# A change to a kernel

A Trainium2 kernel in Tile. Each change is traced through the code before it is run; then its result is given, and at the end why.

## The inputs

From the reference program:

~~~python
D_MODEL = 1024
BATCH = 1
SEQ = 256
DEPTH = 2
GRID_W = 64
CTX_LEN = 256
NORM_EPS = 1e-6
ML_WIDTH = D_MODEL
ML_HEADS = 4
ML_HD = ML_WIDTH // ML_HEADS
ML_CHUNK = 64
ML_M_INIT = -1e30
LRU_WIDTH = D_MODEL
LRU_BLOCKS = 16
LRU_BD = LRU_WIDTH // LRU_BLOCKS
LRU_CONV = 4
LRU_C = 8.0
RW_WIDTH = D_MODEL
RW_HD = 64
RW_HEADS = RW_WIDTH // RW_HD
RW_DECAY_RANK = 64
RW_ICLR_RANK = 64
RW_GATE_RANK = 128
RW_DECAY_SCALE = math.exp(-0.5)
RW_LN_EPS = 64e-5
FFN_HIDDEN = -(-8 * D_MODEL // (3 * 256)) * 256
N_BRANCHES = 3
RW_SPLITS = (RW_WIDTH, RW_WIDTH, RW_WIDTH, 2 * RW_DECAY_RANK, 2 * RW_ICLR_RANK, RW_GATE_RANK)
RW_SEG = 3 * RW_WIDTH + 2 * RW_DECAY_RANK + 2 * RW_ICLR_RANK + RW_GATE_RANK
IN_NAMES = ('ml_q', 'ml_k', 'ml_v', 'ml_o', 'ml_i', 'ml_f', 'lru_x', 'lru_gate', 'rw', 'merge')
IN_SPLITS = (ML_WIDTH, ML_WIDTH, ML_WIDTH, ML_WIDTH, 2 * ML_HEADS, 2 * ML_HEADS, LRU_WIDTH, LRU_WIDTH, RW_SEG, N_BRANCHES * D_MODEL)
IN_WIDTH = sum(IN_SPLITS)
~~~

The reference program's inputs, by name, type and shape:

~~~text
x: float32 [1, 256, 1024]
c: float32 [1, 1024]
ctx: float32 [1, 256, 1024]
c_ctx: float32 [1024]
w_mod: float32 [2, 1024, 6144]
b_mod: float32 [2, 6144]
norm1_w: float32 [2, 1024]
norm2_w: float32 [2, 1024]
w_in: float32 [2, 1024, 12688]
ml_ig_b: float32 [2, 2, 4]
ml_fg_b: float32 [2, 2, 4]
ml_norm_w: float32 [2, 1024]
lru_conv_w: float32 [2, 4, 1024]
lru_conv_b: float32 [2, 1024]
lru_gr_w: float32 [2, 2, 16, 64, 64]
lru_gr_b: float32 [2, 2, 1024]
lru_gi_w: float32 [2, 2, 16, 64, 64]
lru_gi_b: float32 [2, 2, 1024]
lru_lambda: float32 [2, 2, 1024]
rw_mu: float32 [2, 3456]
rw_decay0: float32 [2, 2, 1024]
rw_decay_up: float32 [2, 2, 64, 1024]
rw_iclr0: float32 [2, 2, 1024]
rw_iclr_up: float32 [2, 2, 64, 1024]
rw_gate_up: float32 [2, 128, 1024]
rw_k_k: float32 [2, 1024]
rw_k_a: float32 [2, 1024]
rw_r_k: float32 [2, 1024]
rw_ln_w: float32 [2, 1024]
rw_ln_b: float32 [2, 1024]
out_ml: float32 [2, 1024, 1024]
out_lru: float32 [2, 1024, 1024]
out_rw: float32 [2, 1024, 1024]
w_out: float32 [2, 1024, 1024]
w_ffn_in: float32 [2, 1024, 5632]
w_ffn_out: float32 [2, 2816, 1024]
final_norm_w: float32 [1024]
~~~

## The kernel

This version passes the check below. Parts that the changes do not touch are left out, as marked.

~~~python
import math
from contextlib import ExitStack
import numpy as np
import concourse.bacc as bacc
import concourse.bass as bass
import concourse.tile as tile
from concourse import mybir
from concourse.bass_utils import run_bass_kernel_spmd
F32 = mybir.dt.float32
F32R = mybir.dt.float32r
AF = mybir.ActivationFunctionType
ALU = mybir.AluOpType
# ... lines 13 to 15 left out
L = 2
D = 1024
KC = 8
S = 256
T = 512
# ... lines 21 to 24 left out
MLH = 4
CH = 32
NCH = T // CH
DSC = math.exp(-0.5)
TICK = 3413.0
DML = 4000
COLS = [4800, 4800]
# ... lines 32 to 40 stand in the diff
JW = 4
JD = 6
HK = [2, 4]
MG = [[0, 0], [0, 0]]
# ... lines 45 to 47 left out
WX = 14
ST = 1
# ... lines 50 to 57 stand in the diff
    ("k_k", 8), ("k_a", 8), ("r_k", 8), ("ln_w", 8), ("ln_b", 8), ("ml_norm", 8),
    ("ifb", 2),
# ... lines 60 to 81 left out
NBLK = len(B_IN)
# ... lines 83 to 105 left out
    sm = np.ones((128, S), np.float32)
# ... lines 107 to 123 left out
    vecs = np.zeros((L, 128, NVEC), np.float32)
# ... lines 125 to 127 left out
    wA = np.empty((L, NBLK, 128, 1024), np.float32)
# ... lines 129 to 189 left out
class KB:
    def __init__(self, tc, es, A):
        self.tc, self.nc, self.A, self.es = tc, tc.nc, A, es
        self.sd = "left"
        self.cst = self.pool("cst", 1)
        self.pw = self.pool("pw", 2)
        self.ps = self.pool("ps", 2, space=PSUM)
        self.dr = self.pool("dr", 2, space=DRAM)
        nc = self.nc
        c = self.cst.tile([128, NCST], F32, name="cst")
        nc.scalar.dma_start(out=c, in_=A["cst"])
        self.c = {n: c[:, o:o + k] for n, (o, k) in COFF.items()}
        self.ident = self.c["ident"]
        self.cost, self.cols, self.done = 0.0, 0.0, set()
        self.wx, self.nraw = None, 0
        self.now, self.free, self.locks = 0.0, {"V": 0.0, "S": 0.0}, set()
        self.one = self.cst.tile([128, 1], F32, name="one")
# ... lines 207 to 209 left out
    def pool(self, name, bufs, es=None, **kw):
        return (es or self.es).enter_context(self.tc.tile_pool(name=name, bufs=bufs, **{**({} if "space" in kw else {"reuse_waits": "tile"}), **kw}))
    def psum(self, tag, shape, bufs=None):
        return self.ps.tile(shape, F32, name=tag, tag=tag, bufs=bufs)
    def mm(self, n=T):
        return self.psum("mm", [128, n], 2)
    def sm(self, shape):
        return self.psum("sm", shape, 2)
# ... lines 218 to 224 left out
    def mmul(self, out, lhsT, rhs, start=True, stop=True, quads=False):
        self.nc.tensor.matmul(out, lhsT, rhs, start=start, stop=stop)
        m, n = 1, 1
        for v in lhsT.shape[1:]:
            m *= v
# ... lines 230 to 236 stand in the diff
            c = 10 + 0.5 * n
# ... lines 238 to 244 stand in the diff
        r = ("pe", self.cost + sw, self.cols)
# ... lines 246 to 262 stand in the diff
        eng = mybir.EngineType
        with self.tc.manual_schedule(engines={eng.PE, eng.SP, eng.DVE, eng.Activation, eng.Pool}):
            i = None
            while live:
                if i is None:
# ... lines 268 to 274 stand in the diff
                        tick += TICK
                        slow, count = (1.0 if count > THR else 2.0), 0.0
                    while recent and recent[0][0] < self.now - TICK:
                        recent.pop(0)
                    light = [x for x in ready if x[3]]
                    if light:
                        i = light[0]
                    elif fill in ready:
                        if sum(c for _, c in recent) < cols + (HYS if burst else -HYS):
                            i = fill
                        burst = i is fill
# ... lines 286 to 317 stand in the diff
                    i[2] = v[0]
                i = None
    def split(self, hi, lo, x):
# ... lines 321 to 325 left out
    def rawtile(self):
        self.nraw += 1
        if self.wx is not None and self.nraw % (self.wxn + 2) >= 2:
            return self.wx.tile([128, 1024], F32, name="wx", tag="wx", bufs=self.wxn)
        return self.pw.tile([128, 1024], F32, name="wraw", tag="wraw", bufs=2)
    def more(self, es, n):
        self.wx, self.wxn = self.pool("wx", n, es, side=self.sd), n
        self.nraw = -1
        es.callback(lambda: setattr(self, "wx", None))
    def wraw(self, src, n=1024):
        raw = self.rawtile()
        self.nc.sync.dma_start(out=raw[:, 0:n], in_=src)
        return raw
    def wpart(self, raw, i, n=512, pool=None):
        if pool is None:
            hi, lo = (self.pw.tile([128, 512], F32R, name=x, tag=x, bufs=3) for x in ("whi", "wlo"))
        else:
            hi, lo = (pool.tile([128, 512], F32R, name=x, bufs=4) for x in ("vhi", "vlo"))
        self.split(hi[:, 0:n], lo[:, 0:n], raw[:, 512 * i:512 * i + n])
        return [x.rearrange("p (k c) -> p k c", c=128) for x in (hi, lo)]
    def wload(self, src, n=1024):
        raw = self.wraw(src, n)
# ... lines 348 to 351 left out
    def gemm(self, ps, w, a, t0=0, n=T, start=True, stop=True, koff=0, nk=KC):
# ... lines 353 to 359 left out
    def gemm2(self, pss, blocks, a, t0=0, hooks=None, pool=None, mid=None, raws=None):
# ... lines 361 to 386 left out
    def products(self, jobs, h):
        raw = [self.wraw(self.A["wA"][j[0]]) for j in jobs[:2]]
        w = {}
        self.stores = []
        def part(n, i, first=False):
            hi, lo = (self.pw.tile([128, 512], F32R, name=x, tag=x, bufs=3) for x in ("whi", "wlo"))
# ... lines 393 to 402 stand in the diff
            if store:
                self.stores.append(store)
# ... lines 405 to 411 stand in the diff
            ps = self.mm()
            for k in range(KC):
                if k % 4 == 0:
                    yield ("until", ("w", w_id, 2 * n + k // 4))
                for i, (x, y) in enumerate(((0, 1), (0, 0), (1, 0))):
# ... lines 417 to 429 stand in the diff
    def params(self, l):
        nc = self.nc
        v = self.cst.tile([128, NVEC], F32, name="vecs", tag="vecs", bufs=1)
        nc.scalar.dma_start(out=v, in_=self.A["vecs"][l])
# ... lines 434 to 441 left out
        self.hka, self.omka, self.hnw = d[:, 86:94], d[:, 94:102], d[:, 102:110]
# ... lines 443 to 454 left out
    def rw_pools(self, es):
        self.re = self.pool("re", 1, es, side=self.sd)
        self.rl = self.pool("rl", 1, es, side=self.sd)
    def shifted(self, ps, j, ns, out):
        nc = self.nc
# ... lines 460 to 469 stand in the diff
        return self.pw.tile([128, T], F32, name="stage", tag="stage", bufs=SB)
    def low_gemm(self, l, h, hooks=None, mid=None, raws=None):
        ps = self.two()
        pss = [ps[:, 0], ps[:, 1]]
        self.gemm2(pss, [(l, BLK[n]) for n in ("dd", "ad")], h, hooks=hooks, mid=mid, raws=raws)
        return pss
    def rw_low(self, l, pss):
        nc = self.nc
        V, SC = nc.vector, nc.scalar
        re, rl = self.re, self.rl
        self.low = {}
        for i, n in enumerate(("dd", "ad")):
            x, xd = (re.tile([128, T], F32, name=t, tag=t) for t in (("kap", "th"), ("bp", "ah"))[i])
# ... lines 483 to 489 stand in the diff
            self.low[n] = []
            for d, (a, b) in enumerate(((x, xd), (xd, x))):
# ... lines 492 to 502 stand in the diff
        def take(ps):
# ... lines 504 to 516 stand in the diff
    def rw_gate(self, l, t0):
        nc = self.nc
        self.gate = self.dr.tile([128, KC, T], F32, name="gate")
        yield ("until", ("gd", l))
# ... lines 521 to 547 stand in the diff
        pd = self.pd[q] = self.dr.tile([128, 3, 2, T], F32, name="pd", bufs=4)
        def job(j, i, n, m, ts):
            def take(ps):
                x = self.stage()
                yield from self.shifted(ps[:, ts:], m, (T - ts) // S, x[:, ts:])
# ... lines 553 to 561 left out
    def rw_prep(self, l, u, ctx_out):
        nc = self.nc
        V, G, SC = nc.vector, nc.gpsimd, nc.scalar
        rl, re = self.rl, self.re
        q, s = u // 2, u % 2
        yo = bool(s or ctx_out)
# ... lines 568 to 570 left out
        yield ("until", ("load", l, u))
        if u > 2:
            yield ("until", ("chain", l, u - 3))
        k, r, v, w = self.loaded.pop(u)
        kap = re.tile([128, 2, S], F32, name="kap")
# ... lines 576 to 592 stand in the diff
            for d in range(2):
                c = slice(256 * m + 128 * d, 256 * m + 128 * d + 128)
                self.mmul(ps[:, d], w[0][:, c], x[d][:, ts], True, False)
                self.mmul(ps[:, d], w[1][:, c], x[d][:, ts], False, True)
            return ps
        def wtanh(j, zw):
            p = 2 * q + j
# ... lines 600 to 664 stand in the diff
                        for hd in range(2):
                            R, o = slice(64 * hd, 64 * hd + 64), 64 * (hd ^ j)
                            self.mmul(pss[j][o:o + 64, c, 0:n], bks[j][R, d, c], kr[R, j, d, c, 0:n], quads=True)
                    yield self.took(0.0)
# ... lines 669 to 675 stand in the diff
                    b = 64 * x + 32 - 32 * j
                    nc.sync.dma_start(out=sc1[x, j].rearrange("q s t -> s q t"), in_=Am[b:b + 32, j, :, :, 0:32].rearrange("p d c t -> p (d c) t"))
# ... lines 678 to 717 stand in the diff
            if not j:
                w = self.rw_aux(l, 2 * q + 1)
            bk = yield from rows(j, x)
            bks.append(bk)
# ... lines 722 to 780 stand in the diff
        self.nc.sync.dma_start(out=x, in_=self.A["aux"][l, p])
        return x
    def rw_load(self, l, ctx_out):
        nc, re = self.nc, self.re
# ... lines 785 to 802 left out
    def rw_solve(self, l, u, Am, sc1):
        nc, G, re = self.nc, self.nc.gpsimd, self.re
        if u:
            yield ("until", ("solve", l, u - 1))
        yield ("wait", DMW)
        N = re.tile([64, 32, 32], F32, name="N")
        nc.sync.dma_start(out=N, in_=sc1.rearrange("x h q s t -> (x h q) s t"))
        yield ("wait", DML)
        et = re.tile([64, 256], F32, name="et")
        for i in range(1, 31):
# ... lines 813 to 821 stand in the diff
        nc.sync.dma_start(out=sc2.rearrange("x h q s t -> (x h q) s t"), in_=N)
        yield ("wait", DML)
        for hd in range(2):
# ... lines 825 to 831 stand in the diff
        V, G, SC = nc.vector, nc.gpsimd, nc.scalar
        rl, re = self.rl, self.re
        yield ("until", ("prep", l, n))
        yield ("until", ("solve", l, n))
        u = self.unit.pop(n)
        yo = bool(n % 2 or ctx_out)
# ... lines 838 to 841 left out
        kr, Am, bkT, PL, UV = (u[x] for x in ("kr", "Am", "bkT", "PL", "UV"))
        Sp = self.state if s else None
        yo = bool(s or ctx_out)
        HJ = [(hd, j) for hd in range(2) for j in range(2)]
        R = [slice(64 * hd, 64 * hd + 64) for hd in range(2)]
        def X(hd, j):
            return R[hd ^ j]
        def U(hd, j):
            b = 64 * (hd ^ j) + 32 - 32 * j
            return slice(b, b + 32)
        def Q(hd, j):
            return slice(64 * hd + 32 * j, 64 * hd + 32 * j + 32)
        Y = rl.tile([128, 8, 64], F32, name="Y", bufs=2) if yo else None
        def tokens(i):
            x = self.psum("xy", [128, 2, 64], 1)
            one = i == 0 and Sp is None
            for d in range(2):
# ... lines 859 to 865 stand in the diff
        for i in range(8):
            last = s == 1 and i == 7
            y = None
            if Sp is not None:
                for d in range(2):
                    for hd, j in HJ:
                        self.mmul(x[U(hd, j), d], kr[R[hd], j, d, i, 0:32], Sp[R[hd], j, d], start=False, stop=d == 1)
# ... lines 873 to 883 stand in the diff
                self.locks.add("sc")
                y = self.psum("sc", [128, 2, 64], 1)
                if Sp is not None:
                    for d in range(2):
# ... lines 888 to 894 stand in the diff
                for hd, j in HJ:
                    self.mmul(us[U(hd, j), j, d], Am[U(hd, j), j, d, i, 0:32], xs[U(hd, j), d])
            yield self.took()
# ... lines 898 to 936 stand in the diff
        self.state = Sp
        self.done.add(("chain", l, n))
        if yo:
            yield ("spawn", self.rw_tail(l, n, Y, u["bv"], emit))
    def rw_tail(self, l, u, Y, bv, emit):
        nc = self.nc
        V, G, SC = nc.vector, nc.gpsimd, nc.scalar
        re = self.rl
        q, s = u // 2, u % 2
# ... lines 946 to 968 stand in the diff
        for c in range(8):
            for hd in range(2):
                R = slice(64 * hd, 64 * hd + 64)
                self.mmul(yt[R, :, 32 * c:32 * c + 32], Y[:, c], self.ident[:, R])
        yield self.took()
# ... lines 974 to 985 stand in the diff
        nc = self.nc
        c = self.cst.tile([128, KC, 2], F32, name="cT")
        nc.sync.dma_start(out=c, in_=self.A["cT"])
# ... lines 989 to 992 left out
        return self.cst.tile([128, NMOD, 2], F32, name="modv", tag="modv", bufs=2)
# ... lines 994 to 1025 left out
    def norm_sum(self, x, k, t0, t1=T, pool=None, eng=None):
# ... lines 1027 to 1037 left out
    def norm_root(self, t0, t1=T):
        for _ in self.norm_steps(t0, t1):
            pass
    def norm_steps(self, t0, t1=T):
        nc = self.nc
        V, G = nc.vector, nc.gpsimd
# ... lines 1044 to 1052 left out
        G.tensor_tensor(out=r[:, b0:b1], in0=r[:, b0:b1], in1=self.mhalf.broadcast_to([128, b1 - b0]), op=ALU.pow)
# ... lines 1054 to 1057 left out
    def norm(self, x, t0, t1, new, scale, shift, hh, hl, perm=False, ks=range(KC)):
        nc = self.nc
        V, G, SC = nc.vector, nc.gpsimd, nc.scalar
# ... lines 1061 to 1089 left out
    def spill(self, t0, out, func=None, scale=1.0):
        def take(ps):
            x = self.stage()
            if func is not None or scale != 1.0:
# ... lines 1094 to 1100 stand in the diff
        def take(ps):
            x = self.stage()
            self.nc.scalar.activation(out=x[:, t0:], in_=ps[:, t0:], func=func, scale=scale)
# ... lines 1104 to 1109 left out
        V = nc.vector
# ... lines 1111 to 1117 left out
        V.tensor_tensor(out=z, in0=e, in1=den, op=ALU.mult)
        V.tensor_tensor(out=z2, in0=z, in1=z, op=ALU.mult)
# ... lines 1120 to 1123 left out
        V.tensor_tensor(out=acc, in0=acc, in1=z, op=ALU.mult)
        V.tensor_scalar(e, lam, -1.0, 0.0, ALU.mult, ALU.max)
        V.scalar_tensor_tensor(out=acc, in0=acc, scalar=2.0, in1=e, op0=ALU.mult, op1=ALU.add)
# ... lines 1127 to 1130 left out
        V, G, SC = nc.vector, nc.gpsimd, nc.scalar
        l1 = self.l1
        t0 = 0 if ctx_out else S
        a = l1.tile([128, 2, 2, T], F32, name="la")
        th = l1.tile([128, 2, 2, T], F32, name="lth")
# ... lines 1136 to 1177 left out
        SC.activation(out=th.rearrange(f), in_=th.rearrange(f), func=AF.Sqrt)
# ... lines 1179 to 1195 left out
        V, SC = nc.vector, nc.scalar
        i, f, e, lf, Fc, G, on = (self.m2.tile([128, T], F32, name=f"W{x}", bufs=MB)[0:36] for x in ("00", "10", "01", "11", "02", "12", "03"))
# ... lines 1198 to 1202 left out
        SC.activation(out=e, in_=f, func=AF.Abs)
        SC.activation(out=e, in_=e, func=AF.Exp, scale=-1.0)
        SC.activation(out=e, in_=e, func=AF.Ln, bias=1.0)
        V.scalar_tensor_tensor(out=lf, in0=f, scalar=0.0, in1=e, op0=ALU.min, op1=ALU.subtract)
# ... lines 1207 to 1215 left out
        V.tensor_tensor(out=i, in0=i, in1=Fc, op=ALU.subtract)
        scan(G, i, ALU.max, -1e30)
        V.tensor_tensor(out=f, in0=Fc, in1=G, op=ALU.add)
# ... lines 1219 to 1228 left out
        SC.activation(out=self.em, in_=tp[:, 1], func=AF.Exp, scale=-1.0)
    def ml_head(self, l, hd, src, ctx_out, yd):
        nc = self.nc
        V, G, SC = nc.vector, nc.gpsimd, nc.scalar
        m1, m2 = self.m1, self.m2
        t0 = 0 if ctx_out else S
# ... lines 1235 to 1251 left out
        for sb in range(4):
# ... lines 1253 to 1256 left out
            for d in range(2):
                W = m2.tile([128, T], F32, name=f"W{d}{sb}", bufs=MB)
# ... lines 1259 to 1270 left out
        src = [[[0], [0, 1], [0, 1, 2], [0, 1, 2, 3]], [[0, 1], [1], [0, 1, 2, 3], [0, 1, 3]]]
# ... lines 1272 to 1334 left out
        V, SC = nc.vector, nc.scalar
# ... lines 1336 to 1353 left out
        eng = mybir.EngineType
# ... lines 1355 to 1615 left out
_INS = ["xT", "cT", "vecs", "wA", "wB", "wM", "aux", "gup", "lruw", "fnw", "cst"]
# ... lines 1617 to 1619 left out
    A = {n: nc.dram_tensor(f"in_{n}_dram", lay[n].shape, F32, kind="ExternalInput").ap() for n in _INS}
# ... lines 1621 to 1626 left out
~~~

## The check

Each version is built for the chip and then run in the instruction-level simulator with its race detector on. The run must end, and the outputs must be finite and agree with the reference within bounds. A version can fail by a data race, a semaphore race, a deadlock, NaN or inf, wrong values, a read of memory that it has not written, or a refusal by the build. The simulator fills memory that was never written with NaN and refuses most reads of bytes that still belong to an earlier tile. Tile gives a tile its slot at its first write; tiles of one tag take their slots in the order in which the code first writes them, while other ready work may be reordered; a deadlock over slots is found when the kernel is built.

## Change 1, to the kernel above

~~~diff
--- before.py
+++ after.py
@@ -32,9 +32,9 @@
 GDP = 1
 ORD = [0, 0]
 SL = 1000
-SW = 60
+SW = 230
 THR = 3100
-PW = 2500
+PW = 1700
 HYS = 0
 DMW = 4000
 DMR = 5000
@@ -50,8 +50,9 @@
 NR = [0, 1, 3]
 NB = 2
 MB = 1
-LAT = 110
-WAIT = [0, 0, 0]
+LAT = 60
+PED = 350
+SWL = 60
 VEC = [
     ("norm1_w", 8), ("norm2_w", 8), ("b_mod", 48), ("conv_w", 32), ("conv_b", 8),
     ("gr_b", 16), ("gi_b", 16), ("lam", 16), ("mu", 27), ("decay0", 16), ("iclr0", 16),
@@ -230,7 +231,7 @@
         for v in rhs.shape[1:]:
             n *= v
         if rhs.dtype == F32R:
-            c = 0.42 * n + 3 if n >= 256 else 213
+            c = 0.45 * n + 2 if n >= 256 else 232
         elif m <= 32:
             c = 12 + 0.4 * n
         elif quads:
@@ -238,7 +239,7 @@
         elif m <= 64:
             c = 26 + 0.9 * n
         else:
-            c = 1.72 * n if n > 2 else 30
+            c = 1.72 * n if n > 2 else 205
         self.cost += c
         self.cols += n * lhsT.shape[0] / 128
     def took(self, sw=SW):
@@ -246,17 +247,19 @@
         self.cost = self.cols = 0.0
         return r
     def op(self, e, cost, after=0.0):
-        self.free[e] = max(self.free[e], self.now + LAT, after) + cost
+        self.free[e] = max(self.free[e], self.since - (LAT if e == self.by else 0), after) + cost
         return self.free[e]
     def at(self, e, cost):
-        return ("on", self.op(e, cost) - SL)
+        t = self.op(e, cost)
+        return ("on", t - SL, t + LAT, e)
     def end(self, e, cost):
         return ("at", self.op(e, cost) + LAT)
     def weave(self, tasks, cols):
-        live = [[g, 0.0, None, False] for g in tasks]
+        live = [[g, 0.0, None, False, 0.0, None] for g in tasks]
         fill = live[-1]
         self.now, recent = 0.0, []
         self.free = {"V": 0.0, "S": 0.0, "G": 0.0}
+        import collections; self.stat=collections.Counter(); self.slowt=0
         tick, slow, count, burst = TICK, 1.0, 0.0, False
         def can(c):
             return c is None or (c[1] not in self.locks if c[0] == "lock" else c in self.done)
@@ -268,7 +271,10 @@
                     ok = [x for x in live if can(x[2])]
                     ready = [x for x in ok if x[1] <= self.now]
                     if not ready:
-                        self.now = min(x[1] for x in ok)
+                        nx=min(ok,key=lambda x:x[1]); d=nx[1]-self.now; fr=nx[0].gi_frame; g=nx[0]
+                        while g.gi_yieldfrom is not None: g=g.gi_yieldfrom; fr=g.gi_frame
+                        self.stat[(g.__name__, fr.f_lineno, 'fill' if fill in [x for x in live if not can(x[2])] else 'fillwait')]+=d
+                        self.now = nx[1]
                         continue
                     i = ready[0]
                     while self.now > tick:
@@ -286,32 +292,39 @@
                     i[3] = False
                     if i[2] and i[2][0] == "lock":
                         self.locks.add(i[2][1])
+                        i[4] = self.now
+                    elif i[2]:
+                        i[4] = max(i[4], self.now)
                     i[2] = None
+                self.since, self.by, i[5] = i[4], i[5], None
                 try:
                     k, *v = next(i[0])
                 except StopIteration:
-                    live.remove(i)
+                    live.remove(i);
+                    if i is fill: print('fill done at', self.now)
                     i = None
                     continue
                 if k == "pe":
-                    self.now += v[0] * slow
+                    self.now += v[0] * slow; self.slowt+=v[0]*(slow-1)
                     count += v[1]
                     recent.append((self.now, v[1]))
+                    i[4] = self.now + PED
                     if i is fill:
                         i = None
                     continue
                 if k == "spawn":
-                    live.insert(live.index(i) + 1, [v[0], 0.0, None, False])
+                    live.insert(live.index(i) + 1, [v[0], 0.0, None, False, max(self.now, self.since), None])
                     continue
                 if k == "aside":
-                    live.insert(0, [v[0], 0.0, None, True])
+                    live.insert(0, [v[0], 0.0, None, True, v[1], None])
                     continue
                 if k == "wait":
-                    i[1] = self.now + v[0]
+                    i[1] = i[4] = max(self.now, self.since) + v[0]
                 elif k == "at":
-                    i[1] = v[0]
+                    i[1] = i[4] = v[0]
                 elif k == "on":
                     i[1], i[3] = v[0], True
+                    i[4], i[5] = v[1:] if len(v) > 1 else (v[0], None)
                 elif k == "lock":
                     i[2] = (k, v[0])
                 else:
@@ -393,10 +406,10 @@
             x = raw[n][:, 512 * i:512 * i + 512]
             self.nc.scalar.copy(hi, x)
             if not first:
-                yield self.at("S", 520)
+                yield self.at("S", 615)
             self.nc.vector.tensor_tensor(out=lo, in0=x, in1=hi.bitcast(F32), op=ALU.subtract)
             w[2 * n + i] = [x.rearrange("p (k c) -> p k c", c=128) for x in (hi, lo)]
-            yield self.end("V", 602)
+            yield self.end("V", 760)
             self.done.add(("w", w_id, 2 * n + i))
         def evac(n, ps):
             store = yield from jobs[n][2](ps)
@@ -405,7 +418,7 @@
             self.done.add(("evac", w_id, n))
         w_id = len(self.done)
         for i in range(2):
-            yield ("aside", part(0, i, True))
+            yield ("aside", part(0, i, True), 0.0)
         for n, (_, t0, take) in enumerate(jobs):
             if n > 1:
                 yield ("until", ("evac", w_id, n - 2))
@@ -417,13 +430,13 @@
                     self.mmul(ps[:, t0:], w[2 * n + k // 4][x][:, k % 4], h[y][:, k, t0:], start=k == 0 and i == 0, stop=k == KC - 1 and i == 2)
                     yield self.took(0.0)
                 if k % 4 == 0 and n + 1 < len(jobs):
-                    yield ("aside", part(n + 1, k // 4))
+                    yield ("aside", part(n + 1, k // 4), 0.0)
                     if k == 4 and n + 2 < len(jobs):
                         raw.append(self.wraw(self.A["wA"][jobs[n + 2][0]]))
                 if k == 3:
                     while self.stores:
                         self.stores.pop(0)()
-            yield ("aside", evac(n, ps))
+            yield ("aside", evac(n, ps), self.now + PED)
         yield ("until", ("evac", w_id, len(jobs) - 1))
         while self.stores:
             self.stores.pop(0)()
@@ -460,10 +473,10 @@
         p3 = ps.rearrange("p (s t) -> p s t", s=ns)
         o3 = out.rearrange("p (s t) -> p s t", s=ns)
         nc.scalar.activation(out=o3, in_=p3, func=AF.Identity, scale=self.omm[:, j:j + 1])
-        yield self.at("S", 571)
+        yield self.at("S", 686)
         for a, b in ((slice(1, S), slice(0, S - 1)), (slice(0, S - 1), slice(1, S))):
             nc.vector.scalar_tensor_tensor(out=o3[:, :, a], in0=p3[:, :, b], scalar=self.hmu[:, j:j + 1], in1=o3[:, :, a], op0=ALU.mult, op1=ALU.add)
-            yield self.at("V", 660)
+            yield self.at("V", 748)
     def tmp(self, shape, tag="tmp", bufs=1):
         return self.re.tile(shape, F32, name=tag, tag=tag, bufs=bufs)
     def stage(self, n=T):
@@ -483,7 +496,7 @@
             yield from self.shifted(pss[i], 24 + i, 2, x)
             if n == "dd":
                 SC.activation(out=x, in_=x, func=AF.Tanh)
-                yield self.at("S", 520)
+                yield self.at("S", 632)
             for d in range(2):
                 nc.sync.dma_start(out=xd[64 - 64 * d:128 - 64 * d], in_=x[64 * d:64 * d + 64])
             yield ("wait", DMS)
@@ -492,11 +505,11 @@
                 hi = re.tile([128, T], F32R, name="lowhi", tag="al")
                 st = rl.tile([128, T], F32R, name=f"{n}{d}")
                 SC.copy(st[0:64], a[0:64])
-                yield self.at("S", 520)
+                yield self.at("S", 619)
                 SC.copy(hi[64:128], b[64:128])
-                yield self.at("S", 520)
+                yield self.at("S", 617)
                 V.tensor_tensor(out=st[64:128], in0=b[64:128], in1=hi[64:128].bitcast(F32), op=ALU.subtract)
-                yield self.at("V", 602)
+                yield self.at("V", 689)
                 self.low[n].append(st)
         self.done.add(("low", l))
     def rw_gd(self, l, t0):
@@ -504,13 +517,12 @@
             x = self.stage()
             yield from self.shifted(ps[:, t0:], 26, (T - t0) // S, x[:, t0:])
             self.nc.scalar.activation(out=x[:, t0:], in_=x[:, t0:], func=AF.Tanh, scale=0.5)
-            yield self.at("S", 520)
+            yield self.at("S", 632)
             self.nc.vector.tensor_scalar(x[:, t0:], x[:, t0:], 0.5, 0.5, ALU.mult, ALU.add)
-            yield self.at("V", 335)
-            self.gd = self.rl.tile([128, 2, T], F32R, name="gd", tag="UV", bufs=2)
+            yield self.at("V", 421)
+            self.gd = self.rl.tile([128, 2, T], F32R, name="gd", tag="UV0", bufs=2)
             self.split(self.gd[:, 0, t0:], self.gd[:, 1, t0:], x[:, t0:])
-            self.op("S", 520)
-            yield self.end("V", 602)
+            yield ("at", self.op("V", 693, self.op("S", 620) + LAT) + LAT)
             self.done.add(("gd", l))
             return None
         return ((l, BLK["gd"]), t0, take)
@@ -521,27 +533,27 @@
         raw = self.rl.tile([128, 1024], F32, name="gup", tag="bkT", bufs=2)
         nc.sync.dma_start(out=raw, in_=self.A["gup"][l])
         yield ("wait", 4500)
-        w = self.rl.tile([128, 2, KC, 128], F32R, name="gw", tag="UV", bufs=2)
+        w = [self.rl.tile([128, KC, 128], F32R, name="gw", tag=x, bufs=2) for x in ("UV0", "UV1")]
         for i in range(2):
-            hi, lo = (w[:, x, 4 * i:4 * i + 4].rearrange("p k c -> p (k c)") for x in range(2))
+            hi, lo = (x[:, 4 * i:4 * i + 4].rearrange("p k c -> p (k c)") for x in w)
             x = raw[:, 512 * i:512 * i + 512]
             nc.scalar.copy(hi, x)
-            yield self.at("S", 520)
+            yield self.at("S", 618)
             nc.vector.tensor_tensor(out=lo, in0=x, in1=hi.bitcast(F32), op=ALU.subtract)
-            yield self.end("V", 602)
+            yield self.end("V", 689)
         store = None
         for p in range(KC):
             gp = self.psum(("sc", "xy")[p % 2], [128, T], 1)
             for i, (v, g) in enumerate(((0, 1), (0, 0), (1, 0))):
-                self.mmul(gp[:, t0:], w[:, v, p], self.gd[:, g, t0:], start=i == 0, stop=i == 2)
-            yield self.took()
+                self.mmul(gp[:, t0:], w[v][:, p], self.gd[:, g, t0:], start=i == 0, stop=i == 2)
+            yield self.took(SWL)
             if store:
                 store()
                 yield ("wait", GWT)
             y = self.rl.tile([128, T], F32, name="gy", tag="Y", bufs=2)
             nc.scalar.copy(y[:, t0:], gp[:, t0:])
             store = lambda p=p, y=y: nc.sync.dma_start(out=self.gate[:, p, t0:], in_=y[:, t0:])
-            yield self.at("S", 478)
+            yield self.at("S", 587)
         store()
         self.done.add(("gate", l))
     def rw_proj(self, l, q, ctx_out):
@@ -576,17 +588,15 @@
         kr = rl.tile([128, 2, 2, 8, 64], F32, name="kr", bufs=3)
         Am = rl.tile([128, 2, 2, 8, 64], F32, name="Am", bufs=3)
         PL = rl.tile([128, 2, 2, 8, 1], F32, name="PL", bufs=3)
-        bv = None
-        if yo:
-            bp = re.tile([128, 2, S], F32, name="bp")
+        bp = None
         def ct(x):
             return x.rearrange("p (c t) -> p c t", t=CH)
         def axsplit(x):
             ah, al = (re.tile([128, 512], F32R, name=n) for n in ("ah", "al"))
             SC.copy(ah, x)
-            yield self.at("S", 520)
+            yield self.at("S", 612)
             V.tensor_tensor(out=al, in0=x, in1=ah.bitcast(F32), op=ALU.subtract)
-            yield self.end("V", 602)
+            yield self.end("V", 791)
             return ah, al
         def low(w, x, m):
             ps = self.sm([128, 2, S])
@@ -600,65 +610,67 @@
             th = re.tile([128, 2, S], F32, name="th")
             for d in range(2):
                 SC.activation(out=th[:, d], in_=zw[:, d], func=AF.Tanh, scale=0.5, bias=self.hdec[:, 8 * d + p:8 * d + p + 1])
-                yield self.at("S", 358)
+                yield self.at("S", 470)
             return th
         def decay(j, th, za):
             p = 2 * q + j
             at = re.tile([128, 2, S], F32, name="at")
             for d in range(2):
                 SC.activation(out=at[:, d], in_=za[:, d], func=AF.Tanh, scale=0.5, bias=self.hicl[:, 8 * d + p:8 * d + p + 1])
-                yield self.at("S", 358)
-            V.tensor_scalar(th, th, 1.0, None, ALU.add)
-            yield self.at("V", 335)
+                yield self.at("S", 474)
+            self.locks.discard("sm")
+            SC.activation(out=th, in_=th, func=AF.Identity, bias=self.one)
+            yield self.at("S", 633)
             V.tensor_tensor_scan(th[:, 0], self.c["scanm"], th[:, 0], 0.0, ALU.mult, ALU.add)
-            yield self.at("V", 335)
+            yield self.at("V", 811)
             V.tensor_tensor_scan(th[:, 1, ::-1], self.c["scanm"], th[:, 1, ::-1], 0.0, ALU.mult, ALU.add)
-            yield self.at("V", 335)
+            yield self.at("V", 910)
             pp = re.tile([128, 2, 8, 33], F32, name="pp")
             V.memset(pp[:, 0, :, 0:1], 1.0)
             V.memset(pp[:, 1, :, 32:33], 1.0)
             for d in range(2):
                 SC.activation(out=pp[:, d, :, 1 - d:33 - d], in_=ct(th[:, d]), func=AF.Exp, scale=-0.5 * DSC)
-                yield self.at("S", 307)
+                yield self.at("S", 418)
             SC.activation(out=th, in_=th, func=AF.Exp, scale=0.5 * DSC)
-            self.op("S", 520)
+            self.op("S", 633)
             kt = re.tile([128, 2, S], F32, name="kt")
-            V.tensor_scalar(kt, at, self.hka[:, p:p + 1], self.omka[:, p:p + 1], ALU.mult, ALU.add)
-            yield self.at("V", 456)
+            SC.activation(out=kt, in_=at, func=AF.Identity, scale=self.hka[:, p:p + 1], bias=self.omka[:, p:p + 1])
+            yield self.at("S", 633)
             V.tensor_tensor(out=kt, in0=kt, in1=k[:, j:j + 1].broadcast_to([128, 2, S]), op=ALU.mult)
-            yield self.at("V", 602)
+            yield self.at("V", 776)
             V.tensor_copy(PL[:, j, 0], pp[:, 0, :, 32:33])
             V.tensor_copy(PL[:, j, 1, ::-1], pp[:, 1, :, 0:1])
-            yield self.at("V", 150)
+            yield self.at("V", 373)
             return th, at, pp, kt
         def rows(j, x):
             p = 2 * q + j
             ko, bo = 32 * j, 32 - 32 * j
             cs, at, pp, kt = x
             V.scalar_tensor_tensor(out=at, in0=at, scalar=1.0, in1=kap[:, j:j + 1].broadcast_to([128, 2, S]), op0=ALU.add, op1=ALU.mult)
-            yield self.at("V", 602)
+            yield self.at("V", 756)
             bk = re.tile([128, 2, 8, 64], F32, name="bk", bufs=2)
             for d in range(2):
                 f = (lambda x: x[:, ::-1, ::-1]) if d else (lambda x: x)
                 V.tensor_tensor(out=f(bk[:, d, :, ko:ko + 32]), in0=ct(kt[:, d]), in1=ct(cs[:, d]), op=ALU.mult)
-                yield self.at("V", 335)
+                yield self.at("V", 507)
                 V.scalar_tensor_tensor(out=f(bk[:, d, :, bo:bo + 32]), in0=ct(at[:, d]), scalar=0.5, in1=ct(cs[:, d]), op0=ALU.mult, op1=ALU.mult)
-                yield self.at("V", 335)
+                yield self.at("V", 508)
                 V.tensor_tensor(out=f(kr[:, j, d, :, 0:32]), in0=ct(kap[:, j]), in1=pp[:, d, :, d:32 + d], op=ALU.mult)
-                yield self.at("V", 335)
+                yield self.at("V", 510)
                 if yo:
                     o = kr[:, j, d, :, 32:64]
                     V.tensor_tensor(out=o[:, ::-1] if d else o, in0=ct(r[:, j]), in1=pp[:, d, :, 1 - d:33 - d], op=ALU.mult)
-                    yield self.at("V", 335)
+                    yield self.at("V", 493)
             if yo:
                 V.tensor_tensor(out=bp[:, j], in0=kt[:, 0], in1=kt[:, 1], op=ALU.add)
-                yield self.at("V", 335)
+                yield self.at("V", 500)
                 V.scalar_tensor_tensor(out=bp[:, j], in0=r[:, j], scalar=self.vec("r_k", p), in1=bp[:, j], op0=ALU.mult, op1=ALU.mult)
-                yield self.at("V", 396)
+                yield self.at("V", 509)
             yield ("at", self.free["V"] + LAT)
             return bk
         def chunks(bks):
             for d in range(2):
+                yield ("lock", "sm")
                 pss = [self.sm([128, 8, 64]) for _ in range(2)]
                 for c in range(8):
                     for j in range(2):
@@ -669,7 +681,8 @@
                 mk = self.c["masks"][:, 64 * d:64 * d + n]
                 for j in range(2):
                     V.tensor_tensor(out=Am[:, j, d, :, 0:n], in0=pss[j][:, :, 0:n], in1=mk[:, None, :].broadcast_to([128, 8, n]), op=ALU.mult)
-                    self.op("V", 68 + 8 * n / 0.96)
+                    self.op("V", 155 + 8.3 * n)
+                self.locks.discard("sm")
                 yield ("at", self.free["V"] + LAT)
             for j in range(2):
                 for x in range(2):
@@ -678,40 +691,51 @@
         sq = self.tmp([128, 2, S])
         for j in range(2):
             SC.activation(out=sq[:, j], in_=k[:, j], func=AF.Square, scale=self.vec("k_k", 2 * q + j))
-            yield self.end("S", 358)
+            yield self.end("S", 501)
         w = yield from axsplit(w)
+        yield ("lock", "sm")
         ss = self.sm([128, 4, 2])
         for b in range(4):
             self.mmul(ss[:, b], sq[:, b // 2, 128 * (b % 2):128 * (b % 2) + 128], self.c["bones"])
         yield self.took()
         rn = re.tile([128, 8], F32, name="rn")
         V.tensor_scalar(rn, ss.rearrange("p a b -> p (a b)"), 1e-24, None, ALU.max)
-        t = self.op("V", 80)
+        t = self.op("V", 164)
         G.tensor_tensor(out=rn, in0=rn, in1=self.mhalf.broadcast_to([128, 8]), op=ALU.pow)
         t = self.op("G", PW, t + LAT)
         zw = low(w, self.low["dd"], 0)
-        yield self.took()
+        yield self.took(SWL)
         th = yield from wtanh(0, zw)
+        self.locks.discard("sm")
         yield ("on", t)
         rb = self.tmp([128, 8, 64])
         V.tensor_copy(rb, rn[:, :, None].broadcast_to([128, 8, 64]))
-        yield self.end("V", 335)
+        yield self.end("V", 614)
+        yield ("lock", "sm")
         nps = self.sm([128, 2, S])
         for b in range(4):
             nc.tensor.transpose(nps[:, b // 2, 128 * (b % 2):128 * (b % 2) + 128], rb[:, 2 * b:2 * b + 2].rearrange("p a b -> p (a b)"), self.ident)
         yield ("pe", 440, 512)
         for j in range(2):
             V.scalar_tensor_tensor(out=kap[:, j], in0=k[:, j], scalar=self.vec("k_k", 2 * q + j), in1=nps[:, j], op0=ALU.mult, op1=ALU.mult)
-            yield (self.end if j else self.at)("V", 396)
+            yield (self.end if j else self.at)("V", 476)
+        self.locks.discard("sm")
         sc1 = self.dr.tile([2, 2, 16, 32, 32], F32, name="sc1")
         bks = []
         for j in range(2):
             if j:
                 w = yield from axsplit(w)
+                yield ("lock", "sm")
                 zw = low(w, self.low["dd"], 0)
-                yield self.took()
+                yield self.took(SWL)
+            else:
+                if u:
+                    yield ("until", ("prep", l, u - 1))
+                if yo:
+                    bp = re.tile([128, 2, S], F32, name="bp")
+                yield ("lock", "sm")
             za = low(w, self.low["ad"], 1)
-            yield self.took()
+            yield self.took(SWL)
             if j:
                 th = yield from wtanh(1, zw)
             x = yield from decay(j, th, za)
@@ -722,59 +746,74 @@
             if j:
                 self.done.add(("rows", l, u))
         yield from chunks(bks)
+        yield ("spawn", self.rw_solve(l, u, Am, sc1))
+        yield ("spawn", self.rw_tok(l, u, ctx_out, bks, bp, v, dict(kr=kr, Am=Am, PL=PL)))
+    def rw_tok(self, l, u, ctx_out, bks, bp, v, unit):
+        nc = self.nc
+        V, G, SC = nc.vector, nc.gpsimd, nc.scalar
+        rl = self.rl
+        yo = bool(u % 2 or ctx_out)
+        PL = unit["PL"]
+        HJ = [(hd, j) for hd in range(2) for j in range(2)]
+        R = [slice(64 * hd, 64 * hd + 64) for hd in range(2)]
         for j in range(2):
             G.tensor_tensor(out=bks[j], in0=bks[j], in1=PL[:, j].broadcast_to([128, 2, 8, 64]), op=ALU.mult)
-            t = self.op("G", 1855)
-        yield ("spawn", self.rw_solve(l, u, Am, sc1))
+            t = self.op("G", 1904, self.free["V"])
+        vr = self.tmp([128, 8, 2, 32], "kt")
+        SC.copy(vr[:, ::-1, :, ::-1].rearrange("p c j t -> p j c t"), v.rearrange("p j (c t) -> p j c t", t=CH))
+        self.op("S", 615)
         if u == 0:
             yield ("until", ("gate", l))
         if u > 1:
             yield ("until", ("chain", l, u - 2))
-        yield ("at", t + LAT)
-        bkT = rl.tile([128, 2, 2, 8, 64], F32, name="bkT", bufs=2)
-        def quads(e, out, ps, rows=slice(0, 64)):
-            for hd in range(2):
-                for p in range(2):
-                    x = ps[64 * p + rows.start:64 * p + rows.stop, :, 64 * hd:64 * hd + 64]
-                    (SC.copy if e == "S" else V.tensor_copy)(out(hd, p), x)
-                    yield self.at(e, 334 if e == "V" else 264)
-        def tokens(x):
-            ps = self.sm([128, 4, 128])
-            for m in range(4):
-                nc.tensor.transpose(ps[:, m], x[:, 128 * m:128 * m + 128], self.ident)
-            return ps
-        for j in range(2):
-            for d in range(2):
-                ps = tokens(bks[j][:, d].rearrange("p c t -> p (c t)"))
-                yield ("pe", 440, 512)
-                yield from quads("SV"[d], lambda hd, p: bkT[64 * (hd ^ j):64 * (hd ^ j) + 64, j, d, p::2], ps)
+        UV = [rl.tile([128, 2, 8, 64], F32, name=f"UV{j}", bufs=2) for j in range(2)]
+        for d in range(2):
+            yield ("lock", "sm")
+            ps = self.sm([128, 8, 64])
+            for c in range(8):
+                for hd, j in HJ:
+                    b = 64 * (hd ^ j) + 32 * j
+                    x = vr[R[hd], c, j] if d else v[R[hd], j, CH * c:CH * c + CH]
+                    self.mmul(ps[b:b + 32, c], x, self.ident[R[hd], R[hd]])
+            yield self.took()
+            for j in range(2):
+                SC.copy(UV[j][:, d], ps)
+                t1 = self.at("S", 582)
+                if j:
+                    self.locks.discard("sm")
+                yield t1
+        bv = None
         if yo:
             if u > 1 and (ctx_out or u > 3):
                 yield ("until", ("tail", l, u - 2 if ctx_out else u - 4))
             bv = rl.tile([128, 2, S], F32, name="bv", bufs=2)
+            yield ("lock", "sm")
             bps = self.sm([128, 2, S])
             for hd in range(2):
-                self.mmul(bps[64 * hd:64 * hd + 64], self.c["bones"][:, hd:hd + 1].broadcast_to([128, 64]), bp)
+                self.mmul(bps[R[hd]], self.c["bones"][:, hd:hd + 1].broadcast_to([128, 64]), bp)
             self.cost /= 2
             yield self.took()
             V.tensor_tensor(out=bv, in0=bps, in1=v, op=ALU.mult)
-            yield self.at("V", 602)
-        UV = rl.tile([128, 2, 2, 8, 64], F32, name="UV", bufs=2)
-        vs = []
+            self.locks.discard("sm")
+            yield self.at("V", 691)
+        yield ("at", t + LAT)
+        bkT = rl.tile([128, 2, 2, 8, 64], F32, name="bkT", bufs=2)
         for d in range(2):
-            x = self.tmp([128, 8, 2, 32], "kt" if d else "tmp")
-            SC.copy((x[:, ::-1, :, ::-1] if d else x).rearrange("p c j t -> p j c t"), v.rearrange("p j (c t) -> p j c t", t=CH))
-            vs.append(x)
-            yield self.end("S", 520)
-        for d in range(2):
-            ps = tokens(vs[d].rearrange("p c j t -> p (c j t)"))
-            yield ("pe", 440, 512)
+            yield ("lock", "sm")
+            pss = [self.sm([128, 8, 64]) for _ in range(2)]
+            for c in range(8):
+                for j in range(2):
+                    for hd in range(2):
+                        o = 64 * (hd ^ j)
+                        self.mmul(pss[j][o:o + 64, c], bks[j][R[hd], d, c], self.ident[R[hd], R[hd]], quads=True)
+            yield self.took()
             for j in range(2):
-                def rows(hd, p):
-                    b = 64 * (hd ^ j) + 32 * j
-                    return UV[b:b + 32, j, d, p::2]
-                yield from quads("SV"[d], rows, ps, slice(32 * j, 32 * j + 32))
-        self.unit[u] = dict(kr=kr, Am=Am, bkT=bkT, PL=PL, UV=UV, bv=bv)
+                SC.copy(bkT[:, j, d], pss[j])
+                t1 = self.at("S", 582)
+                if j:
+                    self.locks.discard("sm")
+                yield t1
+        self.unit[u] = dict(unit, bkT=bkT, UV=UV, bv=bv)
         self.done.add(("prep", l, u))
     def rw_aux(self, l, p):
         x = self.re.tile([128, 512], F32, name="ax", bufs=2)
@@ -813,9 +852,9 @@
             w = 31 - i
             tv = et[:, 0:i * w].rearrange("p (a b) -> p a b", b=w)
             G.tensor_tensor(out=tv, in0=N[:, 0:i, i:i + 1].broadcast_to([64, i, w]), in1=N[:, i:i + 1, i + 1:32].broadcast_to([64, i, w]), op=ALU.mult)
-            yield ("on", self.op("G", 130 + 1.74 * i * w) - 1500)
+            yield ("on", self.op("G", 240 + 2.0 * i * w) - 1500)
             G.tensor_tensor(out=N[:, 0:i, i + 1:32], in0=N[:, 0:i, i + 1:32], in1=tv, op=ALU.subtract)
-            yield ("on", self.op("G", 149 + 2.1 * i * w) - 1500)
+            yield ("on", self.op("G", 300 + 1.85 * i * w) - 1500)
         G.memset(N.rearrange("p s t -> p (s t)")[:, 0:1024:33], -1.0)
         yield ("on", self.op("G", 100) + LAT)
         sc2 = self.dr.tile([2, 2, 16, 32, 32], F32, name="sc2")
@@ -825,7 +864,7 @@
             for j in range(2):
                 b = 64 * hd + 32 - 32 * j
                 nc.sync.dma_start(out=Am[b:b + 32, j, :, :, 0:32].rearrange("p d c t -> p (d c) t"), in_=sc2[hd, j].rearrange("q s t -> s q t"))
-        self.ready[u] = self.now + DMR
+        self.ready[u] = max(self.now, self.since) + DMR
         self.done.add(("solve", l, u))
     def rw_chain(self, l, n, ctx_out, emit):
         nc = self.nc
@@ -859,7 +898,7 @@
                 for hd, j in HJ:
                     b = 64 * (hd ^ j) + 32 * j
                     v = slice(b, b + 32)
-                    self.mmul(x[U(hd, j), d], Am[v, j, d, i, 0:32], UV[v, j, d, i], start=d == 0 or one, stop=one)
+                    self.mmul(x[U(hd, j), d], Am[v, j, d, i, 0:32], UV[j][v, d, i], start=d == 0 or one, stop=one)
             return x
         x = tokens(0)
         yield self.took()
@@ -873,11 +912,11 @@
                 yield self.took()
             xs = rl.tile([128, 2, 64], F32, name="xs", bufs=2)
             V.tensor_copy(xs, x)
-            t = self.op("V", 198)
+            t = self.op("V", 288)
             if not last and Sp is not None:
                 sd = rl.tile([128, 2, 2, 64], F32, name="sd")
                 V.tensor_tensor(out=sd, in0=Sp, in1=PL[:, :, :, i].broadcast_to([128, 2, 2, 64]), op=ALU.mult)
-                self.op("V", 335)
+                self.op("V", 527)
             if yo:
                 if "sc" in self.locks:
                     yield ("lock", "sc")
@@ -888,7 +927,7 @@
                         for hd, j in HJ:
                             self.mmul(y[Q(hd, j), d], kr[R[hd], j, d, i, 32:64], Sp[R[hd], j, d], start=d == 0, stop=False)
                     yield self.took(0.0)
-            yield ("at", t + LAT + WAIT[0])
+            yield ("at", t + LAT)
             u2 = self.two()
             us, sp = (u2[:, :, 128 * a:128 * a + 128].rearrange("p j (d v) -> p j d v", v=64) for a in range(2))
             for d in range(2):
@@ -898,39 +937,39 @@
             for hd, j in HJ:
                 b = U(hd, j)
                 if j:
-                    SC.copy(UV[b, j, :, i], us[b, j])
-                    self.op("S", 158)
+                    SC.copy(UV[j][b, :, i], us[b, j])
+                    self.op("S", 256)
                 else:
-                    V.tensor_copy(UV[b, j, :, i], us[b, j])
-                    self.op("V", 198)
+                    V.tensor_copy(UV[j][b, :, i], us[b, j])
+                    self.op("V", 290)
             if i < 7:
                 x = tokens(i + 1)
                 yield self.took(0.0)
-            yield ("at", max(self.free[e] for e in "VS") + LAT + WAIT[1])
+            yield ("at", max(self.free[e] for e in "VS") + LAT)
             Sn = None
             if not last:
                 for d in range(2):
                     for j in range(2):
                         for hd in range(2):
-                            self.mmul(sp[R[hd], j, d], bkT[X(hd, j), j, d, i], UV[X(hd, j), j, d, i], quads=True)
+                            self.mmul(sp[R[hd], j, d], bkT[X(hd, j), j, d, i], UV[j][X(hd, j), d, i], quads=True)
                 yield self.took()
                 Sn = rl.tile([128, 2, 2, 64], F32, name="Sn", bufs=2)
                 if Sp is None:
                     V.tensor_copy(Sn, sp)
                 else:
                     V.tensor_tensor(out=Sn, in0=sp, in1=sd, op=ALU.add)
-            snt = self.op("V", 335) + LAT + WAIT[2]
+            snt = self.op("V", 424) + LAT
             if yo:
                 for d in range(2):
                     for hd, j in HJ:
-                        self.mmul(y[Q(hd, j), d], Am[X(hd, j), j, d, i, 32:64], UV[X(hd, j), j, d, i], start=Sp is None, stop=Sp is None or d == 1)
+                        self.mmul(y[Q(hd, j), d], Am[X(hd, j), j, d, i, 32:64], UV[j][X(hd, j), d, i], start=Sp is None, stop=Sp is None or d == 1)
                 yield self.took()
                 o = Y[:, i:8 - i:7 - 2 * i] if i < 4 else (Y[:, i:6 - i:7 - 2 * i] if i < 7 else Y[:, ::-7])
                 if i < 4:
                     V.tensor_copy(o, y)
                 else:
                     V.tensor_tensor(out=o, in0=y, in1=o, op=ALU.add)
-                self.op("V", 198)
+                self.op("V", 282)
                 self.locks.discard("sc")
             yield ("at", snt)
             Sp = Sn
@@ -946,23 +985,23 @@
         m = re.tile([128, 8], F32, name="m")
         V.tensor_reduce(m, Y, AX.X, ALU.add)
         V.tensor_scalar(m, m, -1.0 / 64, None, ALU.mult)
-        yield self.at("V", 670)
+        yield self.at("V", 950)
         V.tensor_tensor(out=Y, in0=Y, in1=m[:, :, None].broadcast_to([128, 8, 64]), op=ALU.add)
-        yield self.at("V", 602)
+        yield self.at("V", 770)
         sq = re.tile([128, 8, 64], F32, name="ysq", tag="ysq")
         SC.activation(out=sq, in_=Y, func=AF.Square)
-        yield self.at("S", 520)
+        yield self.at("S", 633)
         vr = re.tile([128, 8], F32, name="var")
         V.tensor_reduce(vr, sq, AX.X, ALU.add)
         V.tensor_scalar(vr, vr, 1.0 / 64, 64e-5, ALU.mult, ALU.add)
-        yield self.at("V", 670)
+        yield self.at("V", 851)
         G.tensor_tensor(out=vr, in0=vr, in1=self.mhalf.broadcast_to([128, 8]), op=ALU.pow)
-        yield ("on", self.op("G", 1500))
+        yield ("on", self.op("G", 1738))
         V.tensor_tensor(out=Y, in0=Y, in1=vr[:, :, None].broadcast_to([128, 8, 64]), op=ALU.mult)
         ts = slice(S * s, S * s + S)
         gt = re.tile([128, 2, S], F32, name="gt", tag="ysq")
         nc.sync.dma_start(out=gt, in_=self.gate[:, 2 * q:2 * q + 2, ts])
-        yield self.at("V", 680)
+        yield self.at("V", 910)
         yield ("wait", 2500)
         yield ("lock", "sc")
         yt = self.psum("sc", [128, 2, S], 1)
@@ -974,12 +1013,12 @@
         for j in range(2):
             p = 2 * q + j
             V.scalar_tensor_tensor(out=bv[:, j], in0=yt[:, j], scalar=self.vec("ln_w", p), in1=bv[:, j], op0=ALU.mult, op1=ALU.add)
-            yield self.at("V", 396)
+            yield self.at("V", 474)
         self.locks.discard("sc")
         for j in range(2):
             p = 2 * q + j
             V.scalar_tensor_tensor(out=gt[:, j], in0=bv[:, j], scalar=self.vec("ln_b", p), in1=gt[:, j], op0=ALU.add, op1=ALU.mult)
-            yield self.at("V", 396)
+            yield self.at("V", 511)
         emit(q, s, gt)
         self.done.add(("tail", l, u))
     def cond(self, es):
@@ -1094,7 +1133,7 @@
                 self.nc.scalar.activation(out=x[:, t0:], in_=ps[:, t0:], func=func or AF.Copy, scale=scale)
             else:
                 self.nc.scalar.copy(x[:, t0:], ps[:, t0:])
-            yield self.at("S", 478)
+            yield self.at("S", 587)
             return lambda: self.nc.sync.dma_start(out=out[:, t0:], in_=x[:, t0:])
         return take
     def spill_now(self, t0, out, func=None, scale=1.0):
~~~

### Trace

Step 1. The hunks in order.
- Constants: SW, PW, LAT change; PED and SWL are new; WAIT goes.
- Cost model: `mmul`, `took`, `op`, `at`, `weave`. Task records grow from four to six fields; statistics and a print are added.
- `products`: costs, and `aside` gets a second value.
- `shifted`, `rw_low`: costs only.
- `rw_gd`, `rw_gate`: tag `UV` becomes `UV0` and `UV1`, and `gw` becomes two tiles.
- `rw_prep`: `bp` is allocated late, lock `sm` guards PSUM tag `sm`, and two V ops become activations.
- `rw_tok`: new task with the rest of the old prep. Transposes become matmuls against `ident`, and UV is one tile per j.
- `rw_solve`, `rw_chain`, `rw_tail`, `spill`: costs, the `UV[j][...]` indexing, and no WAIT.

Step 2. Python of the weaver. Does every record have six fields? The initial list, `spawn` and `aside` each build six. `aside` reads `v[1]`; all three printed yields supply it. `at` returns `("on", t - SL, t + LAT, e)`, so `v[1:]` has two members; a short `on` takes `(v[0], None)`. `self.since, self.by, i[5] = i[4], i[5], None` evaluates its right side first. All three WAIT uses in the chain are replaced. The statistics need real generators; the printed tasks are generators, the caller's list is left out.

Step 3. Tag `UV0`, two slots of 4096 bytes. `gd` [128,2,512] is 4096 bytes, `gw` [128,8,128] is 4096, UV0 [128,2,8,64] is 4096. Old total 2 × 8192 = 16384; new 4 × 4096 = 16384. First writes on UV0: gd slot 0, gw[0] slot 1, then UV0 of u=0 and of u=1 on these two slots. On UV1: gw[1] slot 0, u=0 slot 1, u=1 slot 0. Could unit 0 be emitted ahead of the last gate reader? `if u == 0: yield ("until", ("gate", l))` stands before the UV writes. Unit 1 has no such line, but its prep passes `yield ("until", ("prep", l, u - 1))` before spawning its tok, and `prep` of 0 is set after gate. Unit 2 waits for chain 0. The order holds.

Step 4. Gate arithmetic. `w[v][:, p]` is [128,128], from `x[:, 4*i:4*i+4]` filled by 512 columns, i=0 giving p 0..3 and i=1 giving 4..7. It equals the old `w[:, v, p]`.

Step 5. Lock `sm` against two slots. First section: `ss` and `zw`, two tiles, discarded after `wtanh`. Then `nps` alone. j=0: `za` alone, discarded in `decay` after its tanh. j=1: `zw` and `za`, discarded likewise. `chunks` takes two per d. Tok: one, one for `bps`, two for bkT. Does a holder ever wait for an event? Inside each section only `pe` and `on` yields occur; every `until` is before a `lock`. No second lock is taken while one is held. Early discards follow the issue of the reading copies, so the next tile's slot wait points backwards.

Step 6. Event cycles. Prep(u+1) now starts while tok(u) lives. It needs `load`, chain(u-2), then prep(u). Tok(u) needs gate, chain(u-2) and tail(u-2) or tail(u-4). Chain(u-2) needs prep and solve of u-2. Every arrow points to a smaller unit or to an earlier stage of the same one; no cycle.

Step 7. Single-slot tags under the overlap. Before its `until prep`, prep(u+1) writes kap, tmp (sq, rb), ah/al, rn and th. Tok(u) reads bk, v, bp, PL and `kt`-tagged vr. kap(u) and th(u) have their last reads in `rows`, already issued. `bp` is created after `until prep(u-1)`, when the `bps` matmul has been issued; `rows` closes over the variable and sees the new value. For u=0 without yo it stays None and is unread. `kt` of u+1 comes in `decay`, after that until; bk of u+1 too. Disjoint.

Step 8. Tile v(u). Its readers now come after prep(u+1)'s early ACT and PE work. If v had one slot, the v(u+1) DMA on the SP queue would wait for those readers, while an aux DMA behind it would feed `axsplit` of u+1, ahead of the `v` matmuls on PE. That would be a ring. The slot count and the DMA order of `rw_load` are left out, so no fault can be stated. It stays as a risk of D.

Step 9. UV by matmul. b = 64*(hd^j)+32*j: (0,0) gives 0, (0,1) gives 96, (1,0) gives 64, (1,1) gives 32. lhsT is [64,32], `ident[R,R]` is [64,64], out is [32,64]; both operands start at 64*hd. Do two row tiles collide in one bank? The Trainium skill's PSUM page measures collisions per bank and 32-partition quadrant. Row tile 0 writes quadrants 0 and 3, row tile 1 writes 2 and 1, for all c 0, 4, 7. No shared quadrant. Each start clears bits, not data, and nothing accumulates, so columns already written survive.

Step 10. Values. Old rows were `ps[64p+32j+t, m, 64hd+..]` placed at chunk 2m+p, row b. New `ps[b+t, c]` holds the same token and channel, reversed for d=1 by the same `vr` write. `SC.copy(UV[j][:, d], ps)` also fills the U rows with the other j's tokens. Is this read before being replaced? In the chain, `tokens` reads only v rows; the state matmul reads 64 rows after `UV[j][b, :, i]` is written for every (hd, j). At i=0 all four U quadrants are written, likewise 3 and 7. It closes there.

Step 11. bkT. Output `pss[j][o:o+64, c]` with o=64*(hd^j): j=0 puts hd 0 in quadrants 0-1 and hd 1 in 2-3; j=1 swaps them. Each bank keeps row tiles apart by quadrant. Element [t, channel] equals the old quads copy, and all 128 rows are filled by `SC.copy(bkT[:, j, d], pss[j])`. The G multiply by PL is issued before these reads.

Step 12. Activations. `th+1` through Identity with bias `self.one`, and `at*hka+omka` with pointer scale and bias; the ScalarE page allows per-partition pointers for both. `self.one` is created in the constructor; its fill falls in left-out lines 207 to 209.

Step 13. Slots over chain. kr, Am, PL have three; prep(u) waits for chain(u-3). UV and bkT have two; tok(u) waits for chain(u-2). bv waits for tail. `snt` and `ready` alter timing only; Tile supplies the semaphores.

Step 14. Weighing. Arithmetic, quadrants, tags and events are consistent. The riskiest new access is the full-height UV copy, closed by the chain's writes `UV[j][b, :, i]` before the state matmul. The remaining doubt is a queue ring through v's slots in unseen `rw_load`, or an order change elsewhere. A pass is forecast.

Verdict before the run: it passes the check (chance of passing: 69 in 100).

### Result

The version deadlocked.

~~~text
DeadlockException: Deadlock detected!
Tile vecs_17690 (needed by I-17691, InstDMACopy from kernel.py::446) is waiting for a slot of tag 'vecs' (without tag= or offset=, a tile's tag is its name) of pool 'cst' (bufs=1); all of that tag's slots are held by vecs_212.
Tile ysq_10898 (needed by I-10899, InstActivation from kernel.py::992) is waiting for a slot of tag 'ysq' (without tag= or offset=, a tile's tag is its name) of pool 'rl' (bufs=1); all of that tag's slots are held by gt_10388.
Tile wraw_13295 (needed by I-13296, InstDMACopy from kernel.py::1041) is waiting for a slot of tag 'wraw' (without tag= or offset=, a tile's tag is its name) of pool 'pw' (bufs=2); all of that tag's slots are held by wraw_13207, wraw_13260.
If the tiles on a line above must be live at the same time, raise bufs= for their tag or give some of them another tag.
  line 1661, in kernel: with tile.TileContext(nc) as tc:
~~~

## Trying a fix

The message has `ysq_10898` waiting, for I-10899, on the one slot of `ysq` held by `gt_10388`. The activation is `sq` in `rw_tail`; the holder is an earlier tail's `gt`, under the same tag. The `vecs` and `wraw` lines carry higher numbers. Data dependencies point back, so a use of `gt_10388` must be issued after I-10899. That fits two tails overlapping: the earlier issued its `gt` load, then stood at `yield ("lock", "sc")`, which the chain keeps retaking; the next chain ended and spawned its tail. The later `V.tensor_reduce(vr, sq, ...)` then blocks VectorE ahead of the earlier tail's `gt` operation. Nothing printed orders tails; the change's new timing likely exposed this. Tails must exclude each other from `m` on, since `m` and `var` are single too. A lock inside `rw_tail` leaves the chain free.

~~~diff
--- before.py
+++ after.py
@@ -982,4 +982,5 @@
         V, G, SC = nc.vector, nc.gpsimd, nc.scalar
         re = self.rl
+        yield ("lock", "tail")
         q, s = u // 2, u % 2
         m = re.tile([128, 8], F32, name="m")
@@ -1021,4 +1022,5 @@
             yield self.at("V", 511)
         emit(q, s, gt)
+        self.locks.discard("tail")
         self.done.add(("tail", l, u))
     def cond(self, es):
~~~

The next tail writes nothing until the earlier one has issued every `gt` use, provided `emit` issues its uses at once. A holder of `tail` waits only for time or `sc`, and no `sc` holder waits for `tail`. Two `Y` and `bv` slots suffice, because `rw_tok` waits for the older tail. No space is added. The shifted issue order, or a later ring through `v` or `wraw`, may still show a second fault. Chance of passing: 72 in 100.

The patched version passed the check.

The run confirms that keeping two tails apart clears the deadlock; the patched version was not run on a chip. The patch cures the fault and gives up the overlap of adjacent tails, their steps before `sq` included. "Nothing printed orders tails" is too wide: `yield ("until", ("tail", l, u - 2 if ctx_out else u - 4))` in `rw_tok` orders tails further apart. The forecast's condition on `emit` rests on left-out lines.

## Why change 1 failed

The deciding rule comes from the message and the code: one slot is held until its tile's last use is done, and under `manual_schedule` each listed engine's queue keeps the region's emission order. Here `sq` and `gt` share tag `ysq`, so a tail's uses of `gt` must not stand in a queue behind work that waits for the next tail's Square. The same tail stands in the first kernel, where no printed `until` or lock keeps adjacent tails apart either, but the modelled times differ.

On a chip. The build stops while the instructions are being ordered, so no program exists and nothing reaches a chip.

The trace in hindsight. No step visited `rw_tail`'s slots. Step 7 tested "Single-slot tags under the overlap" only between prep and tok. Step 13 said "bv waits for tail"; that guard names `u - 2` or `u - 4`, so with `ctx_out` tails n-1 and n may both be live, and without it tails n-2 and n. Reading `tag="ysq"` twice beside the yielded lock would have shown that the second tail's Square can be emitted before the first tail's last `gt` use.

Step 13's remark that `snt` and `ready` "alter timing only; Tile supplies the semaphores" was false comfort: `now`, `since` and the costs decide which task emits next, and the change rewrote the rules for them. Step 6 examined event arrows but not slot waits combined with queue order, so its "no cycle" covered too little.

Step 5 said only `pe` and `on` yields occur inside the `sm` sections; the `nps` section also yields `self.end`, which is an `at` inside the section, and harmless. Step 8's suspicion, a ring through `v`, is not in the message, and the patched version passed with those waits untouched. Step 14 named the full-height UV copy as the riskiest access and called tags and events consistent, though the `ysq` tag had not been checked; only its "order change elsewhere" left room for the fault.

To carry over. When a change retunes the cost model that orders hand-scheduled tasks, list every tag of the spawned tasks that has fewer slots than instances that can be live at once. Check that the code's fixed order, an `until` or a lock, not modelled time, keeps the older instance's uses from falling behind work that waits for the newer instance's first write.
